# A change to a kernel

A Trainium2 kernel in raw Bass. Each change is traced through the code before it is run; then its result is given, and at the end why.

## The inputs

From the reference program:

~~~python
D_MODEL = 1024
BATCH = 1
SEQ = 1024
DEPTH = 2
CHUNK = 64
N_EVEN = (DEPTH + 1) // 2
N_ODD = DEPTH // 2
A_HEADS = 8
A_KV_HEADS = 2
A_HEAD_DIM = 64
A_WINDOW = 128
A_WIN_CHUNKS = A_WINDOW // CHUNK
ROPE_THETA = 10000.0
B_HEADS = 4
B_HEAD_DIM = 128
B_CONV = 4
NORM_EPS = 1e-6
C_WIDTH = D_MODEL
C_HEADS = 4
C_BLOCK = C_WIDTH // C_HEADS
C_CONV = 4
C_EXP = 8.0
N_GROUPS = 4
EXPERTS_PER_GROUP = 8
N_EXPERTS = N_GROUPS * EXPERTS_PER_GROUP
TOP_K_INNER = 2
D_EXPERT = 512
MOE_BLOCK = 128
DN_ALPHA = (2.0 * DEPTH) ** 0.25
DN_BETA = (8.0 * DEPTH) ** -0.25
LN_EPS = 1e-5
A_Q = A_HEADS * A_HEAD_DIM
A_KV = A_KV_HEADS * A_HEAD_DIM
B_W = B_HEADS * B_HEAD_DIM
HYB_IN = A_Q + 2 * A_KV + 4 * B_W + 2 * B_HEADS
HYB_MIX = A_Q + B_W
HYB_SPLITS = [A_Q, A_Q + A_KV, A_Q + 2 * A_KV, A_Q + 2 * A_KV + 3 * B_W,
              A_Q + 2 * A_KV + 4 * B_W, A_Q + 2 * A_KV + 4 * B_W + B_HEADS]
kernel_name = "hybrid_swa_deltanet_rglru_hmoe"
F32 = jnp.float32
~~~

The reference program's inputs, by name, type and shape:

~~~text
x: float32 [1, 1024, 1024]
positions: int32 [1, 1024]
hyb_w_in: float32 [1, 1024, 2824]
hyb_sinks: float32 [1, 8]
hyb_conv_w: float32 [1, 4, 1536]
hyb_a_log: float32 [1, 4]
hyb_dt_bias: float32 [1, 4]
hyb_norm_g: float32 [1, 128]
hyb_w_out: float32 [1, 1024, 1024]
rec_w_in: float32 [1, 1024, 2048]
rec_conv_w: float32 [1, 4, 1024]
rec_conv_b: float32 [1, 1024]
rec_w_a: float32 [1, 4, 256, 256]
rec_b_a: float32 [1, 1024]
rec_w_x: float32 [1, 4, 256, 256]
rec_b_x: float32 [1, 1024]
rec_lambda: float32 [1, 1024]
rec_w_out: float32 [1, 1024, 1024]
moe_rg_w: float32 [2, 1024, 4]
moe_rg_b: float32 [2, 4]
moe_re_w: float32 [2, 1024, 32]
moe_re_b: float32 [2, 32]
moe_w_gate: float32 [2, 32, 1024, 512]
moe_w_up: float32 [2, 32, 1024, 512]
moe_w_down: float32 [2, 32, 512, 1024]
ln_g: float32 [2, 2, 1024]
ln_b: float32 [2, 2, 1024]
~~~

## The kernel

This version passes the check below. Parts that the changes do not touch are left out, as marked.

~~~python
from contextlib import ExitStack
import numpy as np
import concourse.bass as bass
from concourse import mybir
from concourse.alu_op_type import AluOpType as ALU
ACT = mybir.ActivationFunctionType
F32 = mybir.dt.float32
F32R = mybir.dt.float32r
I32 = mybir.dt.int32
AX = mybir.AxisListType.X
P = 128
SEQ = 1024
D = 1024
NT = SEQ // P
KC = D // P
HALF = 512
# ... lines 17 to 25 left out
F = 512
# ... lines 27 to 31 left out
PIECE = 2048
RAW, EARLY, SPLIT = 6, 3, 4
# ... lines 34 to 71 left out
    def __init__(self, eng, sem, base=0):
        self.eng, self.sem, self.base, self.n = eng, sem, base, 0
# ... lines 74 to 77 left out
def program(nc, a, out):
    ctx = ExitStack()
    with ctx:
        def sb(name, shape, dt=F32, scope=ctx):
            return scope.enter_context(nc.sbuf_tensor(name, shape, dt))
        def sb_both(name, shape, scope=ctx):
            with ExitStack() as passing:
                plain = sb(name, shape, scope=passing)
            return plain, sb(name + "_r", shape, F32R, scope=scope)
        stage_sems = []
        def sem(name):
            stage_sems.append(nc.alloc_semaphore(name))
            return stage_sems[-1]
# ... lines 91 to 94 left out
        h_dram = nc.dram_tensor("h_rows", (SEQ, D), F32, kind="Internal").ap()
        y_dram = nc.dram_tensor("expert_rows", (2 * SEQ, D), F32, kind="Internal").ap()
        ps = ctx.enter_context(nc.psum_tensor("ps", [P, 8, HALF], F32))
        h, h_r = sb_both("h", [P, NT, D])
        hT, hT_r = sb_both("hT", [P, KC, SEQ])
        cst = sb("cst", [P, N_CONST])
        rows = sb("rows", [P, N_ROW])
        gates = sb("gates", [P, 2, NT])
        src_idx = sb("src_idx", [P, TABLE], I32)
        dst_idx = sb("dst_idx", [P, TABLE], I32)
        ctl = sb("ctl", [1, TABLE + 1], I32)
# ... lines 106 to 118 stand in the diff
                raw = sb(f"raw{layer}", [P, EARLY, PIECE], scope=experts)
                landed = [sem(f"landed{layer}{slot}") for slot in range(RAW)]
# ... lines 121 to 127 stand in the diff
        self.nc, self.a, self.sb, self.sem = nc, a, sb, sem
        self.sb_both, self.h_r, self.hT_r = sb_both, h_r, hT_r
        self.ps, self.h, self.hT, self.cst, self.rows = ps, h, hT, cst, rows
        self.gates, self.src_idx, self.dst_idx, self.ctl = gates, src_idx, dst_idx, ctl
# ... lines 132 to 145 left out
def hybrid(m):
    nc, a, sb, sem = m.nc, m.a, m.sb, m.sem
# ... lines 148 to 150 left out
    scope = ExitStack()
    with scope:
        z = sb("z", [P, NT, HALF], scope=scope)
        bkq = sb("bkq", [P, 2, B_HEADS, SEQ], scope=scope)
        vb, vb_r = m.sb_both("vb", [P, NT, B_HEADS, P], scope=scope)
# ... lines 156 to 164 left out
        inner = ExitStack()
        with inner:
            qT = sb("qT", [P, 4, SEQ], scope=inner)
            kT = sb("kT", [P, SEQ], scope=inner)
# ... lines 169 to 174 left out
def project(m, qT, kT, v_tok, z, bkq, vb, vb_r, beta, g_raw):
    nc, a, sb, sem, ps, hT = m.nc, m.a, m.sb, m.sem, m.ps, m.hT
    scope = ExitStack()
    with scope:
        w_vs, w_vs_r = m.sb_both("w_vs", [P, KC, P + 8], scope=scope)
        w_z = sb("w_z", [P, KC, HALF], scope=scope)
        w_ch, w_lo = m.sb_both("w_ch", [P, 2, KC, P], scope=scope)
        x_rest = sb("x_rest", [P, 2, SEQ], F32R, scope=scope)
        conv_w = sb("conv_w", [P, 12, CONV], scope=scope)
        x_hi = ([m.h_r[:, 3 + c, :] for c in range(5)] + [x_rest[:, c, :] for c in range(2)]
                + [w_vs_r[:].rearrange("p c f -> p (c f)")[:, 0:SEQ]])
# ... lines 186 to 191 left out
        raw = sb("raw", [P, 2, CONV - 1 + SEQ], scope=scope)
# ... lines 193 to 200 left out
        s_w = [sem(f"w_ch_in{j}") for j in range(2)]
        proj, evac, post, fin = sem("projected"), sem("evacuated"), sem("posted"), sem("finished")
        conv, silu = sem("convolved"), sem("activated")
# ... lines 204 to 206 left out
        PI = float(np.float32(3.1415925))
        with nc.Block() as block:
            @block.sync
            def _(sp):
                sp.dma_start(w_vs[:], a["w_vs"]).then_inc(s_wv, 16)
                for q in range(4):
                    cols = slice(2 * q * P, 2 * (q + 1) * P)
                    sp.dma_start(hT[:, :, cols], a["xT"][:, :, cols]).then_inc(s_x[q], 16)
# ... lines 215 to 219 left out
                for n in range(N_CH):
                    if n >= 2:
                        sp.wait_ge(proj, 2 * NT + n - 1)
                    sp.dma_start(w_ch[:, n % 2], a["w_ch"][n]).then_inc(s_w[n % 2], 16)
            @block.tensor
            def _(pe):
                pe.wait_ge(s_wv, 16)
                for g in range(2 * NT):
                    t = g % NT
                    w, n = (w_vs, P + 8) if g < NT else (w_z, HALF)
# ... lines 230 to 238 left out
                    mm.then_inc(proj, 1)
                def main(n):
                    pe.wait_ge(w_split, n + 1)
                    pe.wait_ge(evac, 2 * NT if n < 2 else 2 * NT + n - 1)
                    for c in range(KC):
                        if n == 0:
                            pe.wait_ge(x_split, c + 1)
                        for u in range(2):
                            cols = slice(u * HALF, (u + 1) * HALF)
                            mm = three(pe, ps[:, 2 * (n % 2) + u, :], (w_hi(n)[:, c, :], w_lo[:, n % 2, c, :]),
                                       (x_hi[c][:, cols], x_lo[:, c, cols]), c == 0, c == KC - 1)
                    mm.then_inc(proj, 1)
                def after(n):
# ... lines 252 to 260 left out
                    if n < 13:
                        lhs = m.c(C_PERM) if n < N_QK else m.c(C_ONES)
                        for u in range(2):
                            rhs = (raw[:, n % 2, CONV - 1 + u * HALF:CONV - 1 + (u + 1) * HALF] if n < N_QK
                                   else sq[:, n % 2, u * HALF:(u + 1) * HALF])
# ... lines 266 to 277 left out
            def _(act):
                steps = Steps(act, s_act)
                def take_w(n):
                    act.wait_ge(s_w[n % 2], 16 * (n // 2 + 1))
                    if n >= LATER:
                        act.wait_ge(fin, N_QK)
                    act.activation(w_hi(n), w_ch[:, n % 2], ACT.Copy).then_inc(w_taken, 1)
                for g in range(2 * NT):
                    t = g % NT
                    if g == NT:
                        for q in range(4):
                            act.wait_ge(s_x[q], 16)
                        for c in range(KC - 1):
                            act.activation(x_hi[c], hT[:, c, :], ACT.Copy).then_inc(x_taken, 1)
                        act.wait_ge(proj, NT)
                        act.activation(x_hi[KC - 1], hT[:, KC - 1, :], ACT.Copy).then_inc(x_taken, 1)
                        take_w(0)
                        take_w(1)
                    act.wait_ge(proj, g + 1)
                    if g < NT:
                        steps.link(act.activation(v_tok[:, t, :], ps[:, g % 4, 0:P], ACT.Copy))
                        act.activation(small[:, t, :], ps[:, g % 4, P:P + 8], ACT.Copy).then_inc(evac, 1)
# ... lines 300 to 316 left out
                for n in range(N_CH):
                    act.wait_ge(proj, 2 * NT + n + 1)
                    if n >= N_QK + 2:
                        act.wait_ge(conv, n - 1 - N_QK)
                    elif n >= 2:
                        act.wait_ge(fin, n - 1)
                    act.activation(raw[:, n % 2, CONV - 1:].rearrange("p (u f) -> p u f", u=2),
                                   ps[:, 2 * (n % 2):2 * (n % 2) + 2, :], ACT.Copy).then_inc(evac, 1)
# ... lines 325 to 328 left out
                    if n >= N_QK:
                        act.wait_ge(conv, n - N_QK + 1)
# ... lines 331 to 337 left out
            def _(v):
# ... lines 339 to 350 left out
                for k, dst in enumerate((sin, cos)):
# ... lines 352 to 359 left out
                    last = v.tensor_scalar(dst, dst, PI, -PI, ALU.min, ALU.max)
                    if k:
                        last.then_inc(ang, 1)
# ... lines 363 to 370 left out
                def split_w(n):
                    v.wait_ge(w_taken, n + 1)
                    take_low(v, w_lo[:, n % 2], w_ch[:, n % 2], w_hi(n)).then_inc(w_split, 1)
                split_w(0)
                split_w(1)
                v.wait_ge(proj, 2 * NT)
                for c in range(KC):
                    v.wait_ge(x_taken, c + 1)
                    take_low(v, x_lo[:, c, :], hT[:, c, :], x_hi[c]).then_inc(x_split, 1)
# ... lines 380 to 406 left out
                for n in range(N_CH):
                    if n >= N_QK:
# ... lines 409 to 418 left out
                        ins.then_inc(conv, 1)
# ... lines 420 to 424 left out
def attention(m, qT, kT, v_tok, z, inverse, joins):
    nc, sb, sem, ps, hT = m.nc, m.sb, m.sem, m.ps, m.hT
    scope = ExitStack()
    C = P // 2
    with scope:
# ... lines 430 to 436 left out
        s_dve, s_v, before = sem("att_dve"), sem("att_v_back"), sem("att_v_zero")
        raw = lambda t: ps[:, 2 * (t % 2):2 * (t % 2) + 2, :].rearrange("p b (h w) -> p (b h) w", w=P)
        with nc.Block() as block:
# ... lines 440 to 461 left out
            def _(pe):
                def scores(t):
                    if t >= 2:
                        pe.wait_ge(expd, t - 1)
                    for i in range(4):
                        for g in range(A_KV):
                            b = 64 * g
                            for half in range(2):
# ... lines 470 to 475 left out
                                else:
                                    first = t * P - C + C * half
# ... lines 478 to 538 left out
            def _(act):
# ... lines 540 to 551 left out
                def copy_p(t):
# ... lines 553 to 555 left out
                    act.activation(pT[:, t % 2].rearrange("p h w -> p (h w)"), ps[:, 4:6, :].rearrange("p b f -> p (b f)"),
                                   ACT.Copy).then_inc(p_out, 1)
                def copy_y(t):
                    act.wait_ge(mixed, t + 1)
                    act.activation(hT[:, 0:4, t * P:(t + 1) * P], ps[:, 6 + t % 2, :].rearrange("p (c w) -> p c w", w=P),
                                   ACT.Copy).then_inc(y_done, 1)
# ... lines 562 to 568 left out
SUB = 32
def delta_keys(m, bkq, kbg, kg, attnT, beta, g_raw, Gc, glast, at_dram, bt_dram, s_sys):
    nc, sb, sem, ps = m.nc, m.sb, m.sem, m.ps
    scope = ExitStack()
    H = B_HEADS
    with scope:
# ... lines 575 to 588 left out
        with nc.Block() as block:
# ... lines 590 to 622 left out
            def _(act):
                act.wait_ge(b_turned, 1)
                act.activation(bT[:], ps[0:NT * H, 7, 0:P], ACT.Copy).then_inc(bt_out, 1)
                act.wait_ge(gc_out, 1)
                act.activation(bg[:], Gc[:], ACT.Exp).then_inc(bg_exp, 1)
                for t in range(NT):
# ... lines 629 to 640 left out
                    act.activation(ends[:, j], g[:, :, P - 1], ACT.Copy).then_inc(gexp, 1)
# ... lines 642 to 682 left out
            def _(sp):
                sp.wait_ge(bt_out, 1)
                sp.dma_start(bt_dram, bT[:]).then_inc(s_sys, 16)
                for t in range(NT):
                    sp.wait_ge(at_out, t + 1)
                    for b in range(P // SUB):
                        rows = slice(SUB * b, SUB * (b + 1))
                        cols = slice(t * P + SUB * b, t * P + SUB * (b + 1))
                        sp.dma_start(at_dram[t, :, b].rearrange("h j i -> j h i"), bkq[rows, 0, :, cols]).then_inc(s_sys, 16)
class Inverse:
    def __init__(self, m, scope, at_dram, bt_dram, t_dram, s_sys, s_inv):
        sb, sem = m.sb, m.sem
# ... lines 695 to 716 left out
    def eliminate(self, v, steps, j):
        rows, cols = SUB - 1 - j, j + 1
# ... lines 719 to 763 left out
def delta_net(m, z, bkq, vb, kbg, kg, attnT, beta, glast, joins):
    nc, sb, sem, ps, hT = m.nc, m.sb, m.sem, m.ps, m.hT
    scope = ExitStack()
    H = B_HEADS
    PAIRS = NT // 2
    with scope:
# ... lines 770 to 792 left out
        with nc.Block() as block:
# ... lines 794 to 946 left out
            def _(act):
                act.wait_ge(zeroed, 1)
                def copy_uw(t):
# ... lines 950 to 953 left out
                    act.activation(wT[:, j], bank(XB(t)), ACT.Copy)
                    act.activation(u[:, j], bank(TB(t)), ACT.Copy).then_inc(uw_out, 1)
# ... lines 956 to 965 left out
                def copy_y(t):
                    act.wait_ge(y_turned, t + 1)
                    act.activation(hT[:, 4:8, span(t)], bank(YB), ACT.Copy).then_inc(y_done, 1)
                for p in range(PAIRS + 1):
                    join, use = stages(p)
                    for t in use:
                        rms(t)
                    for t in join:
# ... lines 974 to 993 stand in the diff
        s_dve, ax_mm, ax_out, decays, scanned = sem("r_dve"), sem("ax_mm"), sem("ax_out"), sem("r_decays"), sem("scanned")
# ... lines 995 to 1000 stand in the diff
        with nc.Block() as block:
            @block.gpsimd
            def _(pool):
                for c in range(KC):
                    pool.wait_ge(ax_out, 2 * c + 2)
                    pool.tensor_tensor(i[:, c % 2, :], i[:, c % 2, :], xr[:, c, :], ALU.mult).then_inc(driven, 1)
# ... lines 1007 to 1015 stand in the diff
                    if n == 3:
                        sp.dma_start(w_ax[:], a["w_ax"]).then_inc(s_ax, 16)
                    if n in (KC, KC + 1):
                        for t in range(0, 6) if n == KC else range(6, NT):
                            sp.wait_ge(row_ready, t + 1)
                            sp.dma_start(m.h_dram[t * P:(t + 1) * P, :], m.h[:, t, :]).then_inc(rows_stored[t // 6], 16)
            @block.tensor
            def _(pe):
                def project_chunk(n):
# ... lines 1025 to 1028 left out
                    for c in range(KC):
                        if n == 0:
                            pe.wait_ge(x_split, c + 1)
                        for hf in range(2):
                            cols = slice(hf * HALF, (hf + 1) * HALF)
                            mm = three(pe, ps[:, 2 * j + hf, :], (w_hi[:, j, c, :], w_lo[:, j, c, :]),
                                       (x_hi[:, c, cols], x_lo[:, c, cols]), c == 0, c == KC - 1)
# ... lines 1036 to 1062 stand in the diff
                take_w(1)
                act.wait_ge(lam_in, 1)
                act.activation(rate[:, 1, :], rate[:, 1, :], ACT.Exp, scale=-1.0).then_inc(lam_exp, 1)
                act.wait_ge(zero, 1)
                for n in range(KC):
                    act.wait_ge(proj, n + 1)
                    if n >= 2:
                        act.wait_ge(conv, n - 1)
# ... lines 1071 to 1076 stand in the diff
                    n, j = KC + c, c % 2
                    for x, dst in enumerate((r, i)):
                        act.wait_ge(ax_mm, 2 * c + x + 1)
                        if c >= 2:
                            act.wait_ge(scanned, c - 1)
                        act.activation(dst[:, j, :].rearrange("p (u f) -> p u f", u=2), ps[:, 4 + 2 * x:6 + 2 * x, :],
                                       ACT.Sigmoid, bias=vec[:, 5 + x, c:c + 1]).then_inc(ax_out, 1)
# ... lines 1084 to 1089 stand in the diff
                    if c == 5:
                        act.wait_ge(conv, KC)
                    act.activation(gate[:, c, :].rearrange("p (u f) -> p u f", u=2), ps[:, 2 * j:2 * j + 2, :],
                                   ACT.Gelu_apprx_tanh).then_inc(evac, 1)
                    if n + 2 < N:
                        take_w(n + 2)
            @block.vector
            def _(v):
                steps = Steps(v, s_dve)
                v.memset(raw[:, :, 0:CONV - 1], 0.0).then_inc(zero, 1)
# ... lines 1100 to 1105 stand in the diff
                    take_low(v, x_lo[:, c, :], hT[:, c, :], x_hi[:, c, :]).then_inc(x_split, 1)
                split_w(1)
                v.wait_ge(s_vec, 16)
                lam = vec[:, 7, :]
                steps.link(v.tensor_scalar(rate[:, 0, :], lam, -1.0, None, ALU.mult))
# ... lines 1111 to 1116 left out
                for n in range(KC):
                    v.wait_ge(evac, n + 1)
                    dst = xr[:, n, :]
                    steps.link(v.tensor_scalar(dst, raw[:, n % 2, 0:SEQ], vec[:, 0, n:n + 1], vec[:, 4, n:n + 1],
                                               ALU.mult, ALU.add))
                    for k in range(1, CONV):
                        ins = v.scalar_tensor_tensor(dst, raw[:, n % 2, k:k + SEQ], vec[:, k, n:n + 1], dst,
# ... lines 1124 to 1126 left out
                    ins.then_inc(conv, 1)
                    split_w(n + 2)
                    for t in ROWS.get(n, ()):
                        if t == 0:
                            v.wait_ge(s_ln, 16)
# ... lines 1132 to 1137 stand in the diff
                    v.tensor_tensor(gate[:, c, :], gate[:, c, :], den[:, c % 2, :], ALU.mult).then_inc(gated, 1)
                v.wait_ge(rows_stored[1], 16 * 2)
                for c in range(KC):
                    j = c % 2
                    s, hc = root[:, j, :], den[:, j, :]
                    v.wait_ge(decays, c + 1)
                    if c >= 2:
# ... lines 1145 to 1150 stand in the diff
                    v.wait_ge(rooted, c + 1)
                    steps.link(v.tensor_tensor(i[:, j, :], i[:, j, :], s, ALU.mult))
                    v.tensor_tensor_scan(hc, r[:, j, :], i[:, j, :], 0.0, ALU.mult, ALU.add).then_inc(scanned, 1)
                    if KC + c + 2 < N:
                        split_w(KC + c + 2)
                gate_chunk(KC - 1)
def idle(m, pe, bank, n):
    for _ in range(n):
        pe.matmul(m.ps[:, bank, :], m.c(C_ID), m.cst[:, 0:HALF], start=True, stop=True)
def three(pe, out, lhs, rhs, start, stop):
    pe.matmul(out, lhs[0], rhs[0], start=start, stop=False)
    pe.matmul(out, lhs[0], rhs[1], start=False, stop=False)
    return pe.matmul(out, lhs[1], rhs[0], start=False, stop=stop)
def take_low(v, low, whole, high):
    return v.tensor_tensor(low, whole, high.bitcast(F32), ALU.subtract)
class LayerNorm:
# ... lines 1167 to 1172 left out
    def statistics(self, v, steps, t):
        x, st = self.h[:, t, :], self.stats[:, t % 2]
        v.bn_stats(st[:, 0:6], x[:, 0:HALF])
        steps.link(v.bn_stats(st[:, 6:12], x[:, HALF:]))
# ... lines 1177 to 1196 left out
class Route:
    def __init__(self, m, layer, scope):
        sb = lambda x, shape: m.sb(f"{x}_rt{layer}", shape, scope=scope)
# ... lines 1200 to 1206 left out
def mix_and_route(m, layer, raw, landed, y, route):
    nc, a, sb, sem, ps, h, hT, cst = m.nc, m.a, m.sb, m.sem, m.ps, m.h, m.hT, m.cst
    scope = ExitStack()
    n_ = lambda x: f"{x}_o{layer}"
    with scope:
        w_out, w_lo = m.sb_both(n_("w_out"), [P, KC, D], scope=scope)
        w_hi = sb(n_("w_out_hi"), [P, KC, D], F32R, scope=scope)
        y_in, y_hi, y_lo, spent = y
        if y_hi is None:
            spent, y_hi = m.sb_both(n_("y_hi"), [P, KC, SEQ], scope=scope)
        ln = sb(n_("ln"), [P, 2, D], scope=scope)
# ... lines 1218 to 1227 left out
        s_w = [sem(n_(f"w_in{q}")) for q in range(4)]
        y_taken, y_split, w_taken, w_split = (sem(n_(x)) for x in ("y_taken", "y_split", "w_taken", "w_split"))
        proj, summed, varied, rooted, scaled = (sem(n_(x)) for x in ("proj", "summed", "varied", "rooted", "scaled"))
# ... lines 1231 to 1236 left out
        LOW, HIGH = slice(0, KC // 2), slice(KC // 2, KC)
        span = lambda t: slice(t * P, (t + 1) * P)
        LAST = NT - 1
# ... lines 1240 to 1243 left out
        BATCHES = [slice(0, 4), slice(4, 7), slice(7, 8)]
        LG, RK = slice(0, 4 * ROUTES), slice(4 * ROUTES, 4 * (ROUTES + EXPERTS))
# ... lines 1246 to 1248 left out
        with nc.Block() as block:
            @block.gpsimd
            def _(pool):
                pool.wait_ge(s_ln, 32)
                for t in range(NT):
                    pool.wait_ge(gained, t + 1)
                    pool.tensor_tensor(h[:, t, :], h[:, t, :], ln[:, 1, :], ALU.add).then_inc(ready, 1)
            @block.sync
            def _(sp):
                for q in range(4):
                    sp.dma_start(w_out[:, 2 * q:2 * q + 2, :], a["w_out"][layer][:, 2 * q:2 * q + 2, :]).then_inc(s_w[q], 16)
                sp.dma_start(ln[:], a["ln"][layer, 0].partition_broadcast(P)).then_inc(s_ln, 16)
                sp.dma_start(ln_col[:], a["ln_col"][layer]).then_inc(s_ln, 16)
                sp.dma_start(w_route[:], a["w_route"][layer]).then_inc(s_wr, 16)
                residual = a["x"] if layer == 0 else m.h_dram
                sp.dma_start(h[:], residual.rearrange("(t p) d -> p t d", p=P)).then_inc(s_h, 16)
                for k in range(EARLY):
                    load_piece(sp, m, layer, 0, k, raw[:, k, :], landed[k])
# ... lines 1267 to 1271 left out
            def _(pe):
                def project(t, hf, chunks):
                    cols = slice(hf * HALF, (hf + 1) * HALF)
                    for c in chunks:
                        if t == 0 and hf == 0:
                            pe.wait_ge(w_split, c + 1)
                        mm = three(pe, ps[:, 2 * (t % 2) + hf, :], (y_hi[:, c, span(t)], y_lo[:, c, span(t)]),
                                   (w_hi[:, c, cols], w_lo[:, c, cols]), c == 0, c == KC - 1)
                        if c == KC - 1:
                            mm.then_inc(proj, 1)
# ... lines 1282 to 1303 left out
                def rank(k):
                    pe.wait_ge(chosen, k + 1)
                    first = BATCHES[k].start
# ... lines 1307 to 1359 left out
            def _(v):
# ... lines 1361 to 1363 left out
                for kind, n in order:
                    if kind == "y":
                        v.wait_ge(y_taken, n + 1)
                        take_low(v, y_lo[:, :, span(n)], y_in[:, :, span(n)], y_hi[:, :, span(n)]).then_inc(y_split, 1)
                    else:
                        v.wait_ge(w_taken, n + 1)
                        take_low(v, w_lo[:, n, :], w_out[:, n, :], w_hi[:, n, :]).then_inc(w_split, 1)
                v.wait_ge(s_ln, 32)
                v.wait_ge(s_h, 16)
                def normalise(t):
                    st = stats[:, t % 2]
                    for hf in range(2):
# ... lines 1376 to 1379 left out
                        v.wait_ge(proj, 2 * t + hf + 1)
                        v.scalar_tensor_tensor(x, x, ALPHA, ps[:, 2 * (t % 2) + hf, :], ALU.mult, ALU.add).then_inc(summed, 1)
                        v.wait_ge(summed, 2 * t + hf + 1)
# ... lines 1383 to 1392 left out
                def gain(t):
# ... lines 1394 to 1396 left out
                    v.tensor_tensor(by_block(h[:, t, :]), xn[t], by_block(ln[:, 0, :]), ALU.mult).then_inc(gained, 1)
                def shift(t):
                    v.wait_ge(gained, t + 1)
                    v.tensor_tensor(h[:, t, :], h[:, t, :], ln[:, 1, :], ALU.add).then_inc(ready, 1)
# ... lines 1401 to 1482 left out
            def _(act):
                for kind, n in order:
                    if kind == "y":
                        act.activation(y_hi[:, :, span(n)], y_in[:, :, span(n)], ACT.Copy).then_inc(y_taken, 1)
                    else:
                        act.wait_ge(s_w[n // 2], 16)
                        act.activation(w_hi[:, n, :], w_out[:, n, :], ACT.Copy).then_inc(w_taken, 1)
# ... lines 1490 to 1511 left out
class Overflow:
    def __init__(self, m, layer, route, scope):
        sb = lambda x, shape: m.sb(f"{x}_ov{layer}", shape, scope=scope)
        sem = lambda x: m.sem(f"{x}_ov{layer}")
# ... lines 1516 to 1545 left out
    def assign(self, v):
# ... lines 1547 to 1560 left out
        first, hi, bl, used, rank = (self.k[:, n, :] for n in range(5))
# ... lines 1562 to 1600 left out
    def gate(self, v):
# ... lines 1602 to 1608 left out
def expert_blocks(m, layer, raw, landed, route):
    nc, a, sb, sem, ps, cst, hT = m.nc, m.a, m.sb, m.sem, m.ps, m.cst, m.hT
    scope = ExitStack()
    n_ = lambda x: f"{x}_e{layer}"
    with scope:
        more = sb(n_("raw_more"), [P, RAW - EARLY - 1, PIECE], scope=scope)
        w_hi = sb(n_("w_hi"), [P, SPLIT, PIECE], F32R, scope=scope)
        w_lo = sb(n_("w_lo"), [P, SPLIT, PIECE], F32R, scope=scope)
# ... lines 1617 to 1644 left out
        first = lambda q, j: start(q) and j == 0
# ... lines 1646 to 1657 left out
        with nc.Block() as block:
# ... lines 1659 to 1720 left out
            def _(pe):
# ... lines 1722 to 1726 left out
                def into_hidden(j, p, bank, c0):
                    pe.wait_ge(split, p.number() + 1)
                    for c in range(c0, c0 + 4):
                        cols = slice((c - c0) * F, (c - c0 + 1) * F)
                        mm = three(pe, ps[:, bank, :], (x_hi[:, j, c, :], x_lo[:, j, c, :]),
                                   (w_hi[:, p.split, cols], w_lo[:, p.split, cols]), c == 0, c == KC - 1)
                    mm.then_inc(used, 1)
                def out_of_hidden(p, c0):
                    pe.wait_ge(split, p.number() + 1)
                    for c in range(c0, c0 + 2):
                        for half in range(2):
                            at = (c - c0) * D + half * HALF
                            cols = slice(at, at + HALF)
                            mm = three(pe, ps[:, 6 + half, :], (hid_hi[:, c, :], hid_lo[:, c, :]),
                                       (w_hi[:, p.split, cols], w_lo[:, p.split, cols]), c == 0, c == FC - 1)
# ... lines 1742 to 1747 left out
                def body(q, j):
                    b = 2 * q + j
                    pe.wait_ge(x_split, b + 1)
                    if not first(q, j):
# ... lines 1752 to 1754 left out
                    if not first(q, j):
# ... lines 1756 to 1759 left out
                    if not first(q, j):
# ... lines 1761 to 1766 left out
                idle(m, pe, 7, 8)
# ... lines 1768 to 1777 left out
            def _(act):
                def take(p):
# ... lines 1780 to 1782 left out
                    act.activation(w_hi[:, p.split, :], ring[p.raw], ACT.Copy).then_inc(taken, 1)
                def take_x(b, j):
                    act.wait_ge(x_turned, b + 1)
                    act.activation(x_hi[:, j].rearrange("p c w -> p (c w)"), ps[:, 0:2, :].rearrange("p b f -> p (b f)"),
                                   ACT.Copy).then_inc(x_high, 1)
                def take_hidden(b):
                    act.wait_ge(h_turned, b + 1)
                    act.activation(hid_hi[:].rearrange("p c w -> p (c w)"), ps[:, 4, :], ACT.Copy).then_inc(h_high, 1)
                def copy_y(b, j, done):
                    act.wait_ge(used, done)
                    act.wait_ge(y_free, b + 1)
                    act.activation(y[:, j, :], ps[:, 6:8, :].rearrange("p b f -> p (b f)"), ACT.Copy).then_inc(y_out, 1)
                def body(q, j):
                    b = 2 * q + j
                    for k in range(EARLY if first(q, j) else 0, 4):
# ... lines 1798 to 1800 left out
                    if not first(q, j):
                        take(Piece(q, j, 4))
                        act.wait_ge(hid_out, b)
                    act.wait_ge(used, 2 if first(q, j) else 12 * q + 6 * j)
                    act.activation(act_g, ps[:, 2, :], ACT.Silu).then_inc(silu, 1)
                    if not first(q, j):
# ... lines 1807 to 1822 left out
            def _(v):
                def rest(p):
                    v.wait_ge(taken, p.number() + 1)
                    v.tensor_tensor(w_lo[:, p.split, :], ring[p.raw], w_hi[:, p.split, :].bitcast(F32), ALU.subtract
# ... lines 1827 to 1839 left out
                def body(q, j):
                    b = 2 * q + j
                    if not first(q, j):
                        rest(Piece(q, j, 0))
                        multiply(b - 1, 4 if start(q) else 12 * q + 6 * j - 4)
                    for k in range(EARLY - 1 if first(q, j) else 1, 4):
                        rest(Piece(q, j, k))
                    if not first(q, j):
# ... lines 1848 to 1851 left out
                def between(b):
                    if b == 0:
                        over.finish(v)
                    if b == 1:
                        over.gate(v)
                over.assign(v)
                for k in range(EARLY - 1):
                    rest(Piece(0, 0, k))
                rest_x(0, 0)
                r = every_block(v, body, between)
                multiply(2 * r + 1, 12 * r + 8)
# ... lines 1863 to 1869 stand in the diff
    last = out is not None
    with scope:
        y = sb(n_("y"), [P, NT, 2, D], scope=scope)
        diag = sb(n_("diag"), [P, NT, 2, P], scope=scope)
        ln = sb(n_("ln"), [P, 2, D], scope=scope) if last else None
        ln_col = None if last else sb(n_("ln_col"), [P, 2, KC], scope=scope)
# ... lines 1876 to 1881 stand in the diff
            ("gained", "ready", "last_ready", "turned", "ht_out", "high_out", "stored", "dve"))
        LAST = NT - 1
        span = lambda t: slice(t * P, (t + 1) * P)
        half = lambda hf: slice(hf * HALF, (hf + 1) * HALF)
        with nc.Block() as block:
            if last:
                @block.gpsimd
                def _(pool):
                    pool.wait_ge(s_ln, 16)
                    for t in range(LAST):
                        pool.wait_ge(gained, t + 1)
                        pool.tensor_tensor(h[:, t, :], h[:, t, :], ln[:, 1, :], ALU.add).then_inc(ready, 1)
            @block.sync
            def _(sp):
                rows = m.y_dram.rearrange("(k t p) d -> t k p d", k=2, p=P)
                for t in range(NT):
                    for k in range(2):
                        sp.dma_start(y[:, t, k, :], rows[t, k]).then_inc(s_y[t][k], 16)
                    if t == 0 and last:
# ... lines 1901 to 1907 stand in the diff
                    for hf in range(2):
                        sp.wait_ge(last_ready, hf + 1)
                        sp.dma_start(out[0][span(LAST), half(1 - hf)], h[:, LAST, half(1 - hf)]).then_inc(stored, 16)
                    sp.wait_ge(stored, 16 * (NT + 1))
            @block.tensor
            def _(pe):
                def mix(t):
                    pe.wait_ge(spread, t + 1)
                    for hf in range(2):
                        if t >= 2:
                            pe.wait_ge(summed, 2 * (t - 2) + hf + 1)
                        for k in range(2):
                            if hf == 0:
                                pe.wait_ge(s_y[t][k], 16)
                            mm = pe.matmul(ps[:, 2 * (t % 2) + hf, :], diag[:, t, k, :], y[:, t, k, half(hf)],
# ... lines 1923 to 1933 left out
                idle(m, pe, 7, 2)
                for t in range(NT):
                    mix(t)
                    if t >= 2 and not last:
                        turn(t - 2)
                if not last:
# ... lines 1940 to 1942 left out
            def _(v):
# ... lines 1944 to 1950 left out
                def gain(t, cols=slice(0, D)):
                    v.tensor_tensor(h[:, t, cols], h[:, t, cols], ln[:, 0, cols], ALU.mult).then_inc(gained, 1)
                def scale_last(st):
                    v.wait_ge(scaled, NT)
                    v.tensor_scalar(h[:, LAST, HALF:], h[:, LAST, HALF:], st[:, 15:16], st[:, 16:17], ALU.mult, ALU.add
                                    ).then_inc(high_normed, 1)
                for t in range(NT):
                    st = stats[:, t % 2]
                    for hf in range(2):
                        x = h[:, t, half(hf)]
                        v.wait_ge(mixed, 2 * t + hf + 1)
                        v.scalar_tensor_tensor(x, x, ALPHA, ps[:, 2 * (t % 2) + hf, :], ALU.mult, ALU.add).then_inc(summed, 1)
                        v.wait_ge(summed, 2 * t + hf + 1)
                        ins = v.bn_stats(st[:, 6 * hf:6 * hf + 6], x)
                    link(ins)
                    v.bn_aggr(st[:, 12:14], st[:, 0:12]).then_inc(varied, 1)
                    if t and last:
# ... lines 1968 to 1976 left out
                if last:
                    for n, cols in enumerate((half(1), half(0))):
                        if n:
                            v.wait_ge(normed, NT)
                        gain(LAST, cols)
                        v.wait_ge(gained, LAST + n + 1)
                        v.tensor_tensor(h[:, LAST, cols], h[:, LAST, cols], ln[:, 1, cols], ALU.add).then_inc(last_ready, 1)
# ... lines 1984 to 1991 left out
            def _(act):
# ... lines 1993 to 2000 left out
                for t in range(NT):
# ... lines 2002 to 2005 left out
                    cols = half(0) if t == LAST else slice(0, D)
                    act.activation(h[:, t, cols], h[:, t, cols], ACT.Identity, scale=st[:, 15:16], bias=st[:, 16:17]
                                   ).then_inc(normed, 1)
                    if t and not last:
                        evict(t - 1)
                if not last:
                    evict(LAST)
def lay_out(x, positions, hyb_w_in, hyb_sinks, hyb_conv_w, hyb_a_log, hyb_dt_bias, hyb_norm_g,
# ... lines 2014 to 2021 left out
    q = w[:, 0:512].reshape(D, 2, 4, A_HD).transpose(0, 2, 1, 3).reshape(D, 512)
    ch = np.concatenate([q, w[:, 512:640], w[:, 768:2304]], axis=1)
    cols = lambda v: v.reshape(KC, P).T
    rec = rec_w_in[0]
    out = {
# ... lines 2027 to 2032 left out
        "w_ch": tiles(ch),
# ... lines 2034 to 2036 left out
        "w_out": np.stack([hyb_w_out[0], rec_w_out[0]]).reshape(2, KC, P, D).transpose(0, 2, 1, 3),
        "rec_w_ch": tiles(np.concatenate([rec[:, D:], rec[:, :D]], axis=1)),
        "rec_vec": np.stack([cols(v) for v in (*rec_conv_w[0], rec_conv_b[0], rec_b_a[0], rec_b_x[0], rec_lambda[0])], axis=1),
        "w_ax": np.stack([rec_w_a[0], rec_w_x[0]]).reshape(2, 4, 2, P, 2 * P).transpose(3, 0, 1, 2, 4),
# ... lines 2041 to 2059 left out
~~~

## The check

Each version is built for the chip and then run in the instruction-level simulator with its race detector on. The run must end, and the outputs must be finite and agree with the reference within bounds. A version can fail by a data race, a semaphore race, a deadlock, NaN or inf, wrong values, a read of memory that it has not written, or a refusal by the build. The simulator fills memory that was never written with NaN and refuses most reads of bytes that still belong to an earlier tile.

## Change 1, to the kernel above

~~~diff
--- before.py
+++ after.py
@@ -106,13 +106,15 @@
         m = Machine(nc, a, sb, sb_both, sem, ps, h, h_r, hT, hT_r, cst, rows, gates, src_idx, dst_idx, ctl, h_dram, y_dram)
         hybrid(m)
         end_stage()
+        first = ExitStack()
         for layer in range(2):
             y = (hT, None, hT_r, None)
             if layer == 1:
                 place = (nc.sbuf_usable_end - 4 * KC * SEQ) // 64 * 64
                 gate = nc.alloc_sbuf_tensor_at("gelu", [P, KC, SEQ], F32, offset=place)
                 gate_r = nc.alloc_sbuf_tensor_at("gelu_r", [P, KC, SEQ], F32R, offset=place)
-                recurrent(m, gate)
+                with first:
+                    recurrent(m, gate, gate_r, w_ch)
                 y = (gate, hT_r, gate_r, gate)
             experts = ExitStack()
             with experts:
@@ -121,7 +123,9 @@
                 route = Route(m, layer, experts)
                 mix_and_route(m, layer, raw, landed, y, route)
                 expert_blocks(m, layer, raw, landed, route)
-            combine(m, layer, out if layer == 1 else None)
+            if layer == 0:
+                w_ch = sb_both("rw_ch", [P, 2, KC, P], scope=first)
+            combine(m, layer, out if layer == 1 else None, w_ch[0])
             end_stage()
 class Machine:
     def __init__(self, nc, a, sb, sb_both, sem, ps, h, h_r, hT, hT_r, cst, rows, gates, src_idx, dst_idx, ctl, h_dram, y_dram):
@@ -974,20 +978,23 @@
                         copy_uw(t)
                     for t in use:
                         copy_y(t)
-def recurrent(m, gate):
+def recurrent(m, gate, gate_r, w_first):
     nc, a, sb, sem, ps, hT = m.nc, m.a, m.sb, m.sem, m.ps, m.hT
     scope = ExitStack()
     with scope:
-        w_ch, w_lo = m.sb_both("rw_ch", [P, 2, KC, P], scope=scope)
+        w_ch, w_lo = w_first
         w_hi = sb("rw_hi", [P, 2, KC, P], F32R, scope=scope)
         x_hi = sb("rx_hi", [P, KC, SEQ], F32R, scope=scope)
         x_lo = m.hT_r
         r, i, root, den = (m.h[:, 2 * k:2 * k + 2, :] for k in range(4))
-        w_ax = sb("w_ax", [P, 2, 4, 2, 2 * P], scope=scope)
+        w_ax, ax_lo = m.sb_both("w_ax", [P, 2, 4, 2, 2 * P], scope=scope)
         vec = sb("rec_vec", [P, 8, KC], scope=scope)
         rate = sb("rate", [P, 6, KC], scope=scope)
-        xr = sb("xr", [P, KC, SEQ], scope=scope)
-        ln = sb("rec_ln", [P, 2, D], scope=scope)
+        xr, xr_r = m.sb_both("xr", [P, KC, SEQ], scope=scope)
+        ln, ln_r = m.sb_both("rec_ln", [P, 2, D], scope=scope)
+        ax_hi = ln_r[:].rearrange("p s (x k w) -> p s x k w", x=2, k=2)
+        branch = [[gate_r[:, k, :] for k in range(1, 5)], [gate_r[:, k, :] for k in range(4, KC)],
+                  [xr_r[:, 0, :], xr_r[:, 1, :], gate_r[:, 6, :], gate_r[:, 7, :]], [xr_r[:, k, :] for k in range(4)]]
         raw = gate[:, 5:KC, :].rearrange("p c s -> p (c s)")[:, 0:2 * (CONV - 1 + SEQ)].rearrange("p (j s) -> p j s", j=2)
         s_vec, s_ax, s_w = sem("vec_in"), sem("ax_in"), [sem(f"rw_in{j}") for j in range(2)]
         proj, evac, conv, zero = sem("r_proj"), sem("r_evac"), sem("r_conv"), sem("r_zero")
@@ -995,6 +1002,7 @@
         x_taken, x_split, w_taken, w_split = (sem(x) for x in ("rx_taken", "rx_split", "rw_taken", "rw_split"))
         lam_in, lam_exp, rate_out, rooted, prepared = (sem(x) for x in ("lam_in", "lam_exp", "rate_out", "rooted", "prepared"))
         driven, gated, tanhed = sem("r_driven"), sem("r_gated"), sem("r_tanhed")
+        ax_taken, ax_split = sem("r_ax_taken"), sem("r_ax_split")
         s_ln, row_ready, rows_stored = sem("rec_ln_in"), sem("row_ready"), [sem(f"rows_stored{k}") for k in range(2)]
         N = 2 * KC
         ROWS = {1: (0,), 2: (1,), 3: (2, 3), 4: (4,), 5: (5, 6), 6: (7,)}
@@ -1007,9 +1015,8 @@
             @block.sync
             def _(sp):
                 sp.dma_start(vec[:], a["rec_vec"]).then_inc(s_vec, 16)
-                for n in range(N):
-                    if n >= 2:
-                        sp.wait_ge(proj, n - 1)
+                for n in range(2, N):
+                    sp.wait_ge(proj, n - 1)
                     sp.dma_start(w_ch[:, n % 2], a["rec_w_ch"][n]).then_inc(s_w[n % 2], 16)
                     if n == 2:
                         sp.dma_start(ln[:], a["ln"][0, 1].partition_broadcast(P)).then_inc(s_ln, 16)
@@ -1036,27 +1043,44 @@
                     mm.then_inc(proj, 1)
                 def gates_of(c):
                     hd, q = c // 2, c % 2
-                    pe.wait_ge(conv, 2 * hd + 2)
+                    pe.wait_ge(ax_split, 3 * hd + 3)
+                    out = slice(q * P, (q + 1) * P)
                     for x in range(2):
                         if c:
                             pe.wait_ge(ax_out, 2 * c + x - 1)
-                        for hf in range(2):
-                            for kt in range(2):
-                                mm = pe.matmul(ps[:, 4 + 2 * x + hf, :], w_ax[:, x, hd, kt, q * P:(q + 1) * P],
-                                               xr[:, 2 * hd + kt, hf * HALF:(hf + 1) * HALF], start=(kt == 0), stop=(kt == 1))
+                        for kt in range(2):
+                            for hf in range(2):
+                                cols = slice(hf * HALF, (hf + 1) * HALF)
+                                mm = three(pe, ps[:, 4 + 2 * x + hf, :], (ax_hi[:, hd % 2, x, kt, out], ax_lo[:, x, hd, kt, out]),
+                                           (branch[hd][kt][:, cols], branch[hd][2 + kt][:, cols]), kt == 0, kt == 1)
                         mm.then_inc(ax_mm, 1)
-                idle(m, pe, 7, 5)
+                idle(m, pe, 7, 2)
                 for n in range(KC):
                     project_chunk(n)
-                pe.wait_ge(s_ax, 16)
                 for c in range(KC):
                     gates_of(c)
                     project_chunk(KC + c)
             @block.scalar
             def _(act):
                 def take_w(n):
-                    act.wait_ge(s_w[n % 2], 16 * (n // 2 + 1))
+                    if n >= 2:
+                        act.wait_ge(s_w[n % 2], 16 * (n // 2))
                     act.activation(w_hi[:, n % 2], w_ch[:, n % 2], ACT.Copy).then_inc(w_taken, 1)
+                def take_branch(hd):
+                    act.wait_ge(conv, 2 * hd + 2)
+                    if hd:
+                        act.wait_ge(ax_mm, 4 * hd)
+                    if hd == 1:
+                        act.wait_ge(conv, KC)
+                    if hd == 2:
+                        act.wait_ge(driven, 2)
+                        act.wait_ge(ax_split, 3)
+                    for kt in range(2):
+                        act.activation(branch[hd][kt], xr[:, 2 * hd + kt, :], ACT.Copy).then_inc(ax_taken, 1)
+                    if hd == 0:
+                        act.wait_ge(s_ax, 16)
+                        act.wait_ge(row_ready, NT)
+                    act.activation(ax_hi[:, hd % 2], w_ax[:, :, hd], ACT.Copy).then_inc(ax_taken, 1)
                 take_w(0)
                 for c in range(KC):
                     act.activation(x_hi[:, c, :], hT[:, c, :], ACT.Copy).then_inc(x_taken, 1)
@@ -1071,6 +1095,8 @@
                     act.activation(raw[:, n % 2, CONV - 1:].rearrange("p (u f) -> p u f", u=2),
                                    ps[:, 2 * (n % 2):2 * (n % 2) + 2, :], ACT.Copy).then_inc(evac, 1)
                     take_w(n + 2)
+                    if n == 6:
+                        take_branch(0)
                 act.wait_ge(rate_out, 1)
                 act.wait_ge(rows_stored[0], 16 * 6)
                 for c in range(KC):
@@ -1084,6 +1110,8 @@
                     act.wait_ge(ax_out, 2 * c + 2)
                     act.activation(root[:, j, :], r[:, j, :], ACT.Tanh, scale=rate[:, 0, c:c + 1]).then_inc(tanhed, 1)
                     act.activation(r[:, j, :], r[:, j, :], ACT.Exp, scale=rate[:, 5, c:c + 1]).then_inc(decays, 1)
+                    if c % 2 and c < KC - 1:
+                        take_branch(c // 2 + 1)
                     act.wait_ge(prepared, c + 1)
                     act.activation(root[:, j, :], root[:, j, :], ACT.Sqrt).then_inc(rooted, 1)
                     act.wait_ge(proj, n + 1)
@@ -1100,6 +1128,16 @@
                 def split_w(n):
                     v.wait_ge(w_taken, n + 1)
                     take_low(v, w_lo[:, n % 2], w_ch[:, n % 2], w_hi[:, n % 2]).then_inc(w_split, 1)
+                def split_branch(hd):
+                    if hd:
+                        v.wait_ge(ax_mm, 4 * hd)
+                    if hd == 3:
+                        v.wait_ge(driven, 4)
+                    for kt in range(2):
+                        v.wait_ge(ax_taken, 3 * hd + kt + 1)
+                        take_low(v, branch[hd][2 + kt], xr[:, 2 * hd + kt, :], branch[hd][kt]).then_inc(ax_split, 1)
+                    v.wait_ge(ax_taken, 3 * hd + 3)
+                    take_low(v, ax_lo[:, :, hd], w_ax[:, :, hd], ax_hi[:, hd % 2]).then_inc(ax_split, 1)
                 split_w(0)
                 for c in range(KC):
                     v.wait_ge(x_taken, c + 1)
@@ -1132,6 +1170,8 @@
                         row = m.h[:, t, :]
                         steps.link(v.tensor_tensor(row, row, ln[:, 0, :], ALU.mult))
                         v.tensor_tensor(row, row, ln[:, 1, :], ALU.add).then_inc(row_ready, 1)
+                    if n == 6:
+                        split_branch(0)
                 def gate_chunk(c):
                     v.wait_ge(evac, KC + c + 1)
                     v.wait_ge(scanned, c + 1)
@@ -1145,6 +1185,8 @@
                         v.wait_ge(gated, c - 1)
                     steps.link(v.tensor_tensor(hc, r[:, j, :], r[:, j, :], ALU.mult))
                     v.scalar_tensor_tensor(s, hc, 1.0, s, ALU.add, ALU.mult).then_inc(prepared, 1)
+                    if c % 2 and c < KC - 1:
+                        split_branch(c // 2 + 1)
                     if c:
                         gate_chunk(c - 1)
                     v.wait_ge(driven, c + 1)
@@ -1863,7 +1905,7 @@
                 rest(Piece(r, 2, 0))
                 rest_hidden(2 * r + 1)
                 rest(Piece(r, 2, 1))
-def combine(m, layer, out):
+def combine(m, layer, out, w_next):
     nc, a, sb, sem, ps, h, hT = m.nc, m.a, m.sb, m.sem, m.ps, m.h, m.hT
     scope = ExitStack()
     n_ = lambda x: f"{x}_c{layer}"
@@ -1876,6 +1918,7 @@
         stats = sb(n_("stats"), [P, 2, 17], scope=scope)
         eps = sb(n_("eps"), [P, 1], scope=scope)
         s_y = [[sem(n_(f"y{k}_in{t}")) for k in range(2)] for t in range(NT)]
+        s_next = sem(n_("next_w_in"))
         s_ln, spread, mixed, summed, varied, rooted, scaled, normed, high_normed = (sem(n_(x)) for x in
             ("ln_in", "spread", "mixed", "summed", "varied", "rooted", "scaled", "normed", "high_normed"))
         gained, ready, last_ready, turned, copied, high_out, stored, s_dve = (sem(n_(x)) for x in
@@ -1901,7 +1944,11 @@
                         sp.dma_start(ln[:], a["ln"][layer, 1].partition_broadcast(P)).then_inc(s_ln, 16)
                     if t == 1 and not last:
                         sp.dma_start(ln_col[:], a["ln_mid"]).then_inc(s_ln, 16)
-                if last:
+                if not last:
+                    for n in range(2):
+                        sp.dma_start(w_next[:, n], a["rec_w_ch"][n]).then_inc(s_next, 16)
+                    sp.wait_ge(s_next, 32)
+                else:
                     for t in range(LAST):
                         sp.wait_ge(ready, t + 1)
                         sp.dma_start(out[0][span(t), :], h[:, t, :]).then_inc(stored, 16)
~~~

### Trace

1. Hunks in diff order.
   - `program`: an ExitStack `first` holds `rw_ch` (2·8·128·4 = 8 KiB), allocated after layer 0's experts and released after `recurrent`. `recurrent` also receives `gate_r`.
   - `recurrent` setup: `w_ax`, `xr` and `rec_ln` gain F32R aliases. `ax_hi` lies over `ln`. `branch` lies over `gate_r[1..7]` and `xr_r[0..3]`. Semaphores `ax_taken` and `ax_split` are new.
   - sync: weight DMAs start at n = 2.
   - tensor: `gates_of` uses `three` on banks 4–7, waits on `ax_split`, and the `conv` and `s_ax` waits go. `idle` drops to 2.
   - scalar: `take_w` counts change, and `take_branch` runs at n = 6 and at c = 1, 3, 5.
   - vector: `split_branch` runs at the same places.
   - `combine`: DMAs for chunks 0 and 1, with `s_next`.

2. Lifetime of `rw_ch`. It is allocated after `experts` closes and before combine's own scope, so allocations nest. Its DMAs write both halves, then `sp.wait_ge(s_next, 32)` takes the full count of both inside the block. `take_w(0)` and `take_w(1)` read it one stage later without a wait. In layer 1 `w_ch[0]` is only passed; `if not last` skips its use. Preloading is covered.

3. Space. In `recurrent` the stack holds the same tiles as before: `rw_ch` moved below the scope, and the aliases add nothing. In combine the stack holds h and hT 64 KiB, `rw_ch` 8, y 64, diag 8 and small tiles, well below recurrent's 64 + 104 + 32 KiB plus the same constants.

4. Weight counts. The DMA for n = 2 is the first on `s_w[0]`; `take_w(2)` waits `16 * (2 // 2)` = 16. n = 3 gives 16 on `s_w[1]`, n = 8 gives 64 after DMAs 2, 4, 6, 8, and n = 15 gives 112 after seven DMAs. Each DMA waits `proj >= n - 1`, so the PE has finished with chunk n−2. The counts fit.

5. Shapes. `ln` has 2·1024 elements and `ax_hi` is 2 × (2·2·256) = 2·1024. `ax_hi[:, hd % 2]` and `w_ax[:, :, hd]` are both [P, 2, 2, 256], three free dims. The Trainium skill gives the Vector tensor-tensor layout three 3-D patterns and carries the partition count separately, so this can be encoded. PE operands are [P,128] and [P,512], all F32R and written under F32R names by ACT or DVE. `mm` ends on kt = 1, hf = 1, which completes last because the Trainium skill has matmuls complete in program order. kt = 0 opens each bank and kt = 1 only adds; the two hf banks differ, so no start clears another group's bits.

6. First branch, n = 6. ACT: evac 7, `take_w(8)`, then `take_branch(0)`: conv ≥ 2, writes `gate_r[1]` and `[2]`, waits `s_ax` 16 and `row_ready` 8, writes `ax_hi[0]`. Could DVE be stuck before producing `row_ready` 8? DVE at n = 6 needs evac 7 and `w_taken` 9, both issued before `take_branch(0)`; `ROWS[6] = (7,)` then gives the eighth row, and only after it does `split_branch(0)` wait `ax_taken` 1, 2, 3. The cycle does not exist. `w_taken` 9 needs DMA 8, which waits proj 7; PE has that, since evac 7 followed it. `s_ax` comes from the n = 3 DMA.

7. Does branch 0 hit `raw`? `raw` begins at gate row 5 and takes 2·1027 = 2054 floats, into row 7. Rows 1–4 are clear. `ax_hi` covers `ln`, whose last reader is row 7; `row_ready` ≥ 8 closes it for both halves, also for the later write of `ax_hi[1]` on the same engine.

8. Head 1, c = 1. ACT waits conv 4, ax_mm 4 and conv 8, then writes `gate_r[4]` and `[5]`. Row 4 was branch 0's second low part, used by gates 0 and 1; ax_mm 4 counts both. Rows 5–7 were raw; conv 8 frees them. DVE writes rows 6 and 7 after ax_taken 4, which follows ACT's conv 8 wait. PE's `gates_of(2)` waits ax_split 6, exactly two splits of three. PE's chunk 9 comes before that wait.

9. Head 2, c = 3. ACT writes `xr_r[0]` and `[1]` from xr 4 and 5. Readers of old xr 0 and 1: the pool (`driven` 2 means c = 0 and 1 done), `split_branch(0)` (ax_split 3), and ACT itself, before ax_taken 2. The PE no longer reads xr directly. Low parts go to gate rows 6 and 7 after ax_mm 8, when gates 2 and 3 are over. `ax_hi[0]` is free at ax_mm 8.

10. Head 3, c = 5. ax_mm 12 ends gates 4 and 5, so `xr_r[0]` and `[1]` may be replaced; `ax_hi[1]`, read by gates 2 and 3, is free too. DVE's earlier reads are ordered through ax_split → PE → ax_mm. Low parts replace xr 2 and 3: `driven` 4 covers the pool, and ax_taken orders ACT's read in head 1. xr 4..7, which the pool still needs, stay whole. `gates_of(6)` waits 12 = 4·3.

11. Gelu output over branches. Gelu c waits `proj >= KC + c + 1`, which follows `gates_of(c)` on the PE. Rows 1–3 serve gates 0–1, and row 1 is written first at c = 1 after gate 1. Row 4 serves up to gate 3, written at c = 4; row 5 up to gate 3, written at c = 5; rows 6 and 7 up to gate 5, written at c = 6 and 7. Can a head be written over a finished gelu? Heads 1 and 2 write rows 4–7 at c = 1 and 3, before gelu 4; head 3 writes no gate row. Neither direction clashes.

12. Removed waits. The pool reads `xr[c]` after ax_out 2c+2, which descends from ax_mm, ax_split, ax_taken and ACT's `conv >= 2*hd + 2`. The s_ax order reaches DVE through ax_taken 3. In-place `ax_lo` over `w_ax` happens after ACT's copy of that head.

13. Deadlock in the second loop. At c = 1, 3, 5 ACT waits only on older counts and then waits `prepared`, which DVE issues before `split_branch`. DVE then waits ax_taken, issued before ACT's `prepared` wait. At c = 5 the PE reaches ax_mm 12 with ax_split 9 from c = 3, and chunk 13 has w_split from DVE's c = 3. Nothing waits in a ring.

14. Precision: high times high, high times low and low times high replace the plain product, as in the projections, so values stay close. Some PE evac waits and stage-end lines are left out; nothing printed alters them. No fault is found. The riskiest access is ACT's write of `xr_r[0..1]` at head 2, closed by `act.wait_ge(driven, 2)` with `act.wait_ge(ax_split, 3)`. The forecast is a pass.

Verdict before the run: it passes the check (chance of passing: 86 in 100).

### Result

The version passed the check. It also gave the right result on a Trainium2 chip.

## Why change 1 passed

A near version failed with a data race:

~~~text
RaceCondition: Single-core race (core 0)
WRITE(gelu_7076) without proper synchronization with prior op READ(xr_hi) which is PE instruction #5591, but this WRITE is only synchronized with PE instructions through #5585.
Prior Instruction I-7638 :  PE Matmult out=[dt.float32@ps_set+2560:[[4096, 128], [1, 512]]] in=[dt.float32r@xr_hi_set+512:[[2048, 128], [1, 512]], dt.float32r@w_ax_r_set+128:[[4096, 128], [1, 128]]] start_tensor_calc=False stop_tensor_calc=False tile_size=(128, 128) tile_position=(0, 0) 
[cut]
~~~

From that version to this one (the hunks that bear on the fault; 4 others are left out):

~~~diff
--- before.py
+++ after.py
@@ -991,8 +991,9 @@
         vec = sb("rec_vec", [P, 8, KC], scope=scope)
         rate = sb("rate", [P, 6, KC], scope=scope)
-        xr = sb("xr", [P, KC, SEQ], scope=scope)
+        xr, xr_r = m.sb_both("xr", [P, KC, SEQ], scope=scope)
         ln, ln_r = m.sb_both("rec_ln", [P, 2, D], scope=scope)
         ax_hi = ln_r[:].rearrange("p s (x k w) -> p s x k w", x=2, k=2)
-        xr_hi, xr_lo = (sb(f"xr_{x}", [P, 2, SEQ], F32R, scope=scope) for x in ("hi", "lo"))
+        branch = [[gate_r[:, k, :] for k in range(1, 5)], [gate_r[:, k, :] for k in range(4, KC)],
+                  [xr_r[:, 0, :], xr_r[:, 1, :], gate_r[:, 6, :], gate_r[:, 7, :]], [xr_r[:, k, :] for k in range(4)]]
         raw = gate[:, 5:KC, :].rearrange("p c s -> p (c s)")[:, 0:2 * (CONV - 1 + SEQ)].rearrange("p (j s) -> p j s", j=2)
         s_vec, s_ax, s_w = sem("vec_in"), sem("ax_in"), [sem(f"rw_in{j}") for j in range(2)]
@@ -1052,5 +1053,5 @@
                                 cols = slice(hf * HALF, (hf + 1) * HALF)
                                 mm = three(pe, ps[:, 4 + 2 * x + hf, :], (ax_hi[:, hd % 2, x, kt, out], ax_lo[:, x, hd, kt, out]),
-                                           (xr_hi[:, kt, cols], xr_lo[:, kt, cols]), kt == 0, kt == 1)
+                                           (branch[hd][kt][:, cols], branch[hd][2 + kt][:, cols]), kt == 0, kt == 1)
                         mm.then_inc(ax_mm, 1)
                 idle(m, pe, 7, 2)
~~~

The easy place to break is where the four operand halves of each head live. `gate` sits at a fixed `place`, 32 KiB below the usable end, while the other tiles stack up from below.

The near version added `xr_hi` and `xr_lo`, 8 KiB each. Printed sizes alone give 64 (h, hT) + 104 (recurrent) + 16 + 32 (gate) = 216 KiB. The SBUF page gives about 208 usable, so the stack ran into `gelu`. The message names both tensors: a gelu WRITE against a READ of `xr_hi`.

The READ decodes as `gates_of(1)`, x=0, kt=0, hf=1, third product (`ax_lo` times `xr_hi`), the sixth matmul there. The write is ordered only through #5585, six earlier, so it is likely the c=0 Gelu. That waits for chunk 8 (proj 9), which precedes `gates_of(1)`.

The passing line is `branch = [[gate_r[:, k, :] for k in range(1, 5)], ...`. It adds no bytes and omits gate row 0, the row that Gelu writes at that moment. Row 1 is written only after proj 10, behind `gates_of(1)`. The reuse of xr and later gate rows is held by the `ax_mm`, `conv`, `driven` and `ax_split` waits. The deciding rule comes from the message and the code: bytes that one engine reads and another writes need an ordering wait or a barrier between the two.

The trace in hindsight. Steps 3 and 11 decided it: step 3 because the aliases add no bytes, step 11 because each gelu row is written only after the gates that read it. Steps 8 to 10 close the reuse in the other direction. Recounted: 112 for `take_w(15)`, 2054 floats of `raw` ending in row 7, `ax_split` 6 and 12, and chunk 13's split at c=3 all hold. Step 3 never says that `gate` has a fixed address, and step 11 never says that row 0 is left out of `branch`; both matter in the near run. Step 14 left stage ends and some evac waits to unprinted lines; the result settles these for the simulator, and the chip run gave the right result.

To carry over. When scratch operands are added or moved beside a tensor placed at a fixed offset, add the stack up to that offset. For operands aliased onto its rows, check that each row's next write waits for the last matmul that reads it.
